# A change to a kernel

A Trainium2 kernel in Tile for eight cores. Each change is traced through the code before it is run; then its result is given, and at the end why.

## The inputs

From the reference program:

~~~python
D_MODEL = 1024
BATCH = 1
SEQ = 256
DEPTH = 2
CHUNK = 64
N_MIXERS = 2
NORM_EPS = 1e-6
ATTN_HEADS = 16
ATTN_KV_HEADS = 4
ATTN_HEAD_DIM = 64
ATTN_GROUP = ATTN_HEADS // ATTN_KV_HEADS
ATTN_WINDOW = 128
WINDOW_CHUNKS = ATTN_WINDOW // CHUNK
ROPE_THETA = 10000.0
ATTN_IN_DIM = (ATTN_HEADS + 2 * ATTN_KV_HEADS) * ATTN_HEAD_DIM
HGRN_HEADS = 8
HGRN_KEY_DIM = D_MODEL // HGRN_HEADS
HGRN_VAL_DIM = D_MODEL // HGRN_HEADS
HGRN_IN_DIM = 4 * D_MODEL
PEER_HEADS = 8
PEER_N_KEYS = 128
PEER_N_EXPERTS = PEER_N_KEYS * PEER_N_KEYS
PEER_TOPK = 16
PEER_QUERY_DIM = 256
PEER_HALF = PEER_QUERY_DIM // 2
PEER_BLOCK = 128
N_ATTN_LAYERS = (DEPTH + N_MIXERS - 1) // N_MIXERS
N_HGRN_LAYERS = DEPTH // N_MIXERS
kernel_name = "hybrid_swa_hgrn2_peer_trunk"
_drawn_inputs = setup_float32
def setup_float32(seed: int = 0) -> dict:
    key = jax.random.key(0)
    ks = jax.random.split(key, 16)
    f32 = jnp.float32
    nrm = lambda k, shape, scale: jax.random.normal(k, shape, f32) * scale
    return {
        'x': nrm(ks[0], (BATCH, SEQ, D_MODEL), 1.0),
        'mixer_norm': 1.0 + nrm(ks[1], (DEPTH, D_MODEL), 0.01),
        'attn_w_in': nrm(ks[2], (N_ATTN_LAYERS, D_MODEL, ATTN_IN_DIM), D_MODEL ** -0.5),
        'attn_sinks': nrm(ks[3], (N_ATTN_LAYERS, ATTN_HEADS), 0.5),
        'attn_w_out': nrm(ks[4], (N_ATTN_LAYERS, ATTN_HEADS * ATTN_HEAD_DIM, D_MODEL), (ATTN_HEADS * ATTN_HEAD_DIM) ** -0.5),
        'hgrn_w_in': nrm(ks[5], (N_HGRN_LAYERS, D_MODEL, HGRN_IN_DIM), D_MODEL ** -0.5),
        'hgrn_lb_raw': nrm(ks[6], (N_HGRN_LAYERS, HGRN_HEADS * HGRN_KEY_DIM), 0.5),
        'hgrn_out_norm': 1.0 + nrm(ks[7], (N_HGRN_LAYERS, HGRN_VAL_DIM), 0.01),
        'hgrn_w_out': nrm(ks[8], (N_HGRN_LAYERS, D_MODEL, D_MODEL), D_MODEL ** -0.5),
        'ffn_norm': 1.0 + nrm(ks[9], (DEPTH, D_MODEL), 0.01),
        'peer_w_q': nrm(ks[10], (DEPTH, D_MODEL, PEER_HEADS * PEER_QUERY_DIM), D_MODEL ** -0.5),
        'peer_sub_keys': nrm(ks[11], (DEPTH, PEER_HEADS, 2, PEER_N_KEYS, PEER_HALF), PEER_HALF ** -0.5),
        'peer_u': nrm(ks[12], (DEPTH, PEER_N_EXPERTS, D_MODEL), D_MODEL ** -0.5),
        'peer_v': nrm(ks[13], (DEPTH, PEER_N_EXPERTS, D_MODEL), D_MODEL ** -0.5),
        'final_norm': 1.0 + nrm(ks[14], (D_MODEL,), 0.01),
    }
def setup_float32(seed=0):
    import zlib
    import numpy as np
    out = dict(_drawn_inputs(seed))
    spreads = {}
    factors = {'mixer_norm': 6.552,
     'attn_sinks': 8.0,
     'hgrn_out_norm': 42.442,
     'ffn_norm': 25.16,
     'peer_sub_keys': 2.669,
     'peer_u': 2.932,
     'final_norm': 33.047}
    for name, (base, spread) in spreads.items():
        noise = np.random.default_rng([zlib.crc32(name.encode()), seed]).standard_normal(out[name].shape)
        drawn = base * np.exp(spread * noise) if base else spread * noise
        out[name] = __import__('jax').numpy.asarray(drawn.astype(out[name].dtype))
    for name, factor in factors.items():
        out[name] = (out[name] * factor).astype(out[name].dtype)
    return out
def setup_inputs():
    return {k: jnp.asarray(v).astype(jnp.bfloat16) for k, v in setup_float32(0).items()}
~~~

## The kernel

This version passes the check below. Parts that the changes do not touch are left out, as marked.

~~~python
import numpy as np
import ml_dtypes
from concourse import mybir
import concourse.bass as bass
BF = mybir.dt.bfloat16
F32 = mybir.dt.float32
U16 = mybir.dt.uint16
U32 = mybir.dt.uint32
AF = mybir.ActivationFunctionType
OP = mybir.AluOpType
# ... lines 11 to 16 stand in the diff
def _tables():
    p = np.arange(128)
    bf = ml_dtypes.bfloat16
    ident = np.eye(128)
    iota = np.broadcast_to(np.arange(128)[None, :], (128, 128))
    grid = np.broadcast_to(np.repeat(np.arange(16), 16)[None, :], (128, 256))
    stack = (p[:, None] % 32 == np.arange(32)[None, :]).astype(np.float64)
    blk = (p[:, None] // 32 == np.arange(4)[None, :]).astype(np.float64)
    ones = np.ones((128, 128))
    cb = np.concatenate([ident, iota, grid, stack, blk, ones], 1).astype(bf)
    pos = np.arange(256, dtype=np.float64)
    inv = 10000.0 ** (-np.arange(0, 64, 2, dtype=np.float64) / 64)
    ang = (pos.astype(np.float32)[:, None] * inv.astype(np.float32)[None, :]).astype(np.float64)
    cos = np.concatenate([np.cos(ang), np.cos(ang)], 1).reshape(2, 128, 64).transpose(1, 0, 2).reshape(128, 128)
    sin = np.concatenate([-np.sin(ang), np.sin(ang)], 1).reshape(2, 128, 64).transpose(1, 0, 2).reshape(128, 128)
    cf = np.concatenate([ident, cos, sin], 1).astype(np.float32)
    s = p[:, None]
    t = p[None, :]
    m = []
    for l in range(7):
# ... lines 37 to 52 stand in the diff
            n = cc.remote_dma_broadcast_einops(dst, src, remote_sem=recv, **kw)
            cc.wait_inc(recv, n, acquire=[dst])
    def a2a(dst, src):
        exchange(dst, src, rearrange="R p S f -> S p R f")
# ... lines 57 to 62 stand in the diff
    pt = es.enter_context(tc.psum_pool(name="pt", bufs=2))
    def bank(shape, dt=F32):
        return ps.tile(shape, dt, name="bank", tag="bank")
# ... lines 66 to 71 stand in the diff
    identb = cb[:, 0:128]
    iota = cb[:, 128:256]
    grid = cb[:, 256:512].rearrange("p (i k) -> p i k", i=16)
    stack = cb[:, 512:544]
    blk = cb[:, 544:548]
    onesb = cb[:, 548:676]
    identf = cf[:, 0:128]
# ... lines 79 to 84 stand in the diff
    kT = pp.tile([128, 2, 2, 128], BF, name="kT")
    iotaT = pp.tile([128, 128, 16], BF, name="iotaT")
    ap_ = ExitStack()
    at = ap_.enter_context(tc.sbuf_pool(name="at", bufs=1))
    xn_ = at.tile([128, 2, 1024], BF, name="xnat")
    w = at.tile([128, 8, 256], BF, name="w")
    sk = at.tile([128, 2], BF, name="sk")
    Y.dma_start(out=cb[:], in_=cb_d[:])
    xv = ins["x"][0].rearrange("(j p) d -> p j d", p=128)
    Y.dma_start(out=xn_[:, 0], in_=xv[:, 0])
    Y.dma_start(out=xn_[:, 1], in_=xv[:, 1])
    Y.dma_start(out=gr[0:16, :], in_=ins["mixer_norm"].rearrange("l (k p) -> (l k) p", p=128))
    Y.dma_start(out=gr[16:32, :], in_=ins["ffn_norm"].rearrange("l (k p) -> (l k) p", p=128))
    Y.dma_start(out=gr[32:40, :], in_=ins["final_norm"].rearrange("(k p) -> k p", p=128))
    Y.dma_start(out=gr[40:41, :], in_=ins["hgrn_out_norm"][:, :])
    wv_ = ins["attn_w_in"][0].rearrange("(k p) c -> p k c", p=128)
    kvh = pid // 2
    Y.dma_start(out=w[:, :, 0:128], in_=wv_[:, :, bass.ds(pid * 128, 128)])
    Y.dma_start(out=w[:, :, 128:192], in_=wv_[:, :, bass.ds(kvh * 64 + 1024, 64)])
    Y.dma_start(out=w[:, :, 192:256], in_=wv_[:, :, bass.ds(kvh * 64 + 1280, 64)])
    Y.dma_start(out=cf[:], in_=cf_d[:])
    Y.dma_start(out=sk[:], in_=ins["attn_sinks"][0:1, bass.ds(pid * 2, 2)].partition_broadcast(128))
    G.tensor_copy(iotaT[:], iota.unsqueeze(2).broadcast_to([128, 128, 16]))
    def gate(dst, ev):
        S.copy(dst, ev)
    def load_wq(l, ev=None):
        t = pp.tile([128, 8, 256], BF, name=f"wq{l}", tag="wq")
        if ev is not None:
            gate(t[0:1, 0, 0:1], ev)
        Y.dma_start(out=t[:], in_=ins["peer_w_q"][l].rearrange("(k p) c -> p k c", p=128)[:, :, bass.ds(pid * 256, 256)])
        return t
    def load_keys(l, ev=None):
        kn = pp.tile([128, 2, 128], BF, name="kn", tag="kn")
        if ev is not None:
            gate(kn[0:1, 0, 0:1], ev)
        Y.dma_start(out=kn[:], in_=ins["peer_sub_keys"][l, bass.ds(pid, 1)].rearrange("h c k d -> k (h c) d"))
        return kn
    def turn_keys(l, kn):
        b = pt.tile([128, 2, 128], BF, name="tb", tag="tb")
        for i in range(2):
            T.transpose(b[:, i], kn[:, i], identb)
        V.tensor_copy(kT[:, l], b[:])
    def load_wo(dst, w_, ev=None):
        wv = w_.rearrange("(k p) c -> p k c", p=128)
        for k in range(0, 8, 2):
# ... lines 130 to 159 stand in the diff
            vts[l][c] = t
    load_wo(wo, ins["attn_w_out"][0])
    gb = pt.tile([128, 41], BF, name="tb", tag="tb")
    T.transpose(gb[:], gr[:], identb[0:41, 0:41])
    V.tensor_copy(gT[:], gb[:])
    g_mix = [gT[:, 0:8], gT[:, 8:16]]
    g_ffn = [gT[:, 16:24], gT[:, 24:32]]
    g_fin = gT[:, 32:40]
    g_hg = gT[:, 40:41]
    xT = at.tile([128, 8, 256], BF, name="xT")
    for j in range(2):
        b = pt.tile([128, 8, 128], BF, name="tb", tag="tb")
        for k in range(8):
            T.transpose(b[:, k], xn_[:, j, k * 128 : (k + 1) * 128], identb)
        if j == 0:
            V.tensor_copy(xT[:, :, 0:128], b[:])
        else:
            S.copy(xT[:, :, 128:256], b[:])
# ... lines 178 to 180 left out
    for j in range(2):
        S.activation(sq[:], xn_[:, j], AF.Square, accum_out=ssq[:, j : j + 1])
    S.activation(rs[:], ssq[:], AF.Ln, scale=1.0 / 1024, bias=eps[:])
    S.activation(rs[:], rs[:], AF.Exp, scale=-0.5)
    whi = at.tile([128, 8, 256], BF, name="whi")
    wlo = at.tile([128, 8, 256], BF, name="wlo")
    for k in range(8):
        V.tensor_scalar(whi[:, k], w[:, k], g_mix[0][:, k : k + 1], None, OP.mult)
    for k in range(8):
        V.scalar_tensor_tensor(wlo[:, k], w[:, k], g_mix[0][:, k : k + 1], whi[:, k], OP.mult, OP.subtract)
    xo = pp.tile([128, 8, 32], BF, name="xo")
    V.tensor_copy(xo[:], xT[:, :, bass.ds(pid * 32, 32)])
    qkv = bank([128, 2, 256])
    for j in range(2):
        for k in range(8):
            for i, ww in enumerate((whi, wlo)):
                T.matmul(qkv[:, j], xT[:, k, j * 128 : (j + 1) * 128], ww[:, k], start=(k == 0 and i == 0), stop=(k == 7 and i == 1))
    cosr = at.tile([128, 2, 64], F32, name="cosr")
    sinr = at.tile([128, 2, 64], F32, name="sinr")
    rsb = rs[:].unsqueeze(2).broadcast_to([128, 2, 64])
    V.tensor_tensor(cosr[:], cosT, rsb, OP.mult)
    V.tensor_tensor(sinr[:], sinT, rsb, OP.mult)
# ... lines 203 to 206 left out
    V.tensor_tensor(A[:], qk4, cosr[:].unsqueeze(2).broadcast_to([128, 2, 3, 64]), OP.mult)
    for o, i in ((0, 32), (32, 0)):
        V.tensor_tensor(B[:, :, :, o : o + 32], qk4[:, :, :, i : i + 32], sinr[:, :, o : o + 32].unsqueeze(2).broadcast_to([128, 2, 3, 32]), OP.mult)
    V.tensor_tensor(C[:, :, 0:3], A[:], B[:], OP.add)
    G.tensor_tensor(C[:, :, 3], A[:, :, 2], B[:, :, 2], OP.add)
    v32 = at.tile([128, 2, 64], F32, name="v32")
    V.tensor_tensor(v32[:], qkv[:, :, 192:256], rsb, OP.mult)
    vw = at.tile([128, 2, 2, 2, 64], BF, name="vw")
    G.memset(vw[64:128, :, 1, 0, :], 0.0)
    G.tensor_copy(vw[:, 0, 0], v32[:])
    G.tensor_tensor(vw[:, 1, 0], v32[:], vw[:, 0, 0], OP.subtract)
    for i in range(2):
        G.tensor_copy(vw[0:64, i, 1], vw[0:64, i, 0])
        G.tensor_copy(vw[64:128, i, 1, 1], vw[64:128, i, 0, 0])
    TQ = bank([128, 2, 256])
    for j in range(2):
        for g in range(2):
            T.transpose(TQ[:, g, j * 128 : (j + 1) * 128], C[:, j, 2 * g : 2 * g + 2, :].rearrange("p h f -> p (h f)"), identf)
    qh = at.tile([128, 2, 256], BF, name="qh")
    ql = at.tile([128, 2, 256], BF, name="ql")
    S.copy(qh[:], TQ[:])
    V.tensor_tensor(ql[:], TQ[:], qh[:], OP.subtract)
    nsk = at.tile([128, 2], F32, name="nsk")
    V.tensor_scalar(nsk[:], sk[:], -1.0, None, OP.mult)
# ... lines 231 to 235 left out
    PT = bank([128, 4, 128])
    for hh in range(2):
        r = slice(64 * hh, 64 * hh + 64)
        sc = bank([128, 2, 128])
        V.memset(sc[0:64, 0, 64:128], NEG)
        for c in range(4):
            j, par = c // 2, c % 2
            o = slice(64 * par, 64 * par + 64)
            cs = slice(c * 64, c * 64 + 64)
            if par:
                pieces = [(slice(0, 128), slice((c - 1) * 64, (c + 1) * 64))]
            else:
                pieces = [(slice(0, 64), cs)]
                if c:
                    pieces.append((slice(64, 128), slice((c - 1) * 64, c * 64)))
            for oc, kc in pieces:
                for i, (a, b) in enumerate(((qh, qh), (qh, ql), (ql, qh))):
                    T.matmul(sc[o, j, oc], a[r, 0, cs], b[r, 1, kc], start=(i == 0), stop=(i == 2))
        V.tensor_reduce(mx[:, hh], sc[:], AX.X, OP.max)
        V.tensor_scalar(nm[:, hh], mx[:, hh], -0.125, nsk[:, hh : hh + 1], OP.mult, OP.min)
        V.tensor_scalar(se[:, hh], nm[:, hh], nsk[:, hh : hh + 1], None, OP.subtract)
        for j in range(2):
            S.activation(P[:, hh, j], sc[:, j], AF.Exp, scale=0.125, bias=nm[:, hh, j : j + 1], accum_out=den[:, hh, j : j + 1])
    S.activation(se[:], se[:], AF.Exp)
    V.tensor_tensor(den[:], den[:], se[:], OP.add)
    V.reciprocal(den[:], den[:])
    for hh in range(2):
        for j in range(2):
            V.tensor_scalar(P[:, hh, j], P[:, hh, j], den[:, hh, j : j + 1], None, OP.mult)
            T.transpose(PT[:, hh * 2 + j], P[:, hh, j], identf)
    ph = at.tile([128, 4, 128], BF, name="ph")
    pl = at.tile([128, 4, 128], BF, name="pl")
    S.copy(ph[:], PT[:])
    V.tensor_tensor(pl[:], PT[:], ph[:], OP.subtract)
    oT = bank([128, 256])
    for hh in range(2):
        for c in range(4):
            j, par = c // 2, c % 2
            vv = vw[:, :, 1 - par, j]
            src = slice(64 * par, 64 * par + 64)
            for i, (a, b) in enumerate(((0, ph), (0, pl), (1, ph))):
                T.matmul(oT[64 * hh : 64 * hh + 64, c * 64 : c * 64 + 64], vv[:, a], b[:, hh * 2 + j, src], start=(i == 0), stop=(i == 2))
    osb = at.tile([128, 8, 32], F32, name="osb")
    V.tensor_copy(osb[:], oT[:].rearrange("p (s t) -> p s t", s=8))
    orc = pp.tile([128, 8, 32], F32, name="orc")
    a2a(orc[:], osb[:])
# ... lines 282 to 288 stand in the diff
        if hi_lo:
            oh = pp.tile([128, 8, 2, 32], BF, name="oh")
            S.copy(oh[:, :, 0], rc)
            V.tensor_tensor(oh[:, :, 1], rc, oh[:, :, 0], OP.subtract)
            r = lambda k: oh[:, k].rearrange("p a t -> p (a t)")
        else:
            r = lambda k: rc[:, k]
        po = bank([128, 8, n * 32])
        for d in range(8):
            for k in range(8):
                T.matmul(po[:, d], wo_cur[0][:, k, d * 128 : (d + 1) * 128], r(k), start=(k == 0), stop=(k == 7))
        return po
    wo_cur = [wo]
    po = proj_out(orc[:], True)
    V.tensor_tensor(h[:], xo[:], po[:, :, 0:32], OP.add)
    V.tensor_tensor(h[:], h[:], po[:, :, 32:64], OP.add)
    def norm(pool, gain):
# ... lines 306 to 311 stand in the diff
        for k in range(8):
            T.matmul(ss[:], onesb, hs[:, k], start=(k == 0), stop=(k == 7))
        S.activation(rb[:], ss[:], AF.Ln, scale=1.0 / 1024, bias=eps[:])
        S.activation(rb[:], rb[:], AF.Exp, scale=-0.5)
# ... lines 316 to 326 stand in the diff
            xf = norm(pe, g_ffn[l])
            xb = pe.tile([128, 8, 32], BF, name="xb")
            S.copy(xb[:], xf[:])
            xa = pe.tile([128, 8, 256], BF, name="xa")
            parts = [xa]
            if l == 0:
                xlo = pe.tile([128, 8, 32], BF, name="xlo")
                V.tensor_tensor(xlo[:], xf[:], xb[:], OP.subtract)
                xl = pe.tile([128, 8, 256], BF, name="xl")
                parts.append(xl)
                with tc.collective(replica_groups=RG, shared_outs=[xa[:], xl[:]], sems=2) as cc:
                    ns = []
                    for sem, dst, src in zip(cc.sems, (xa, xl), (xb, xlo)):
                        ns.append(cc.remote_dma_broadcast_einops(dst[:], src[:].rearrange("p k t -> p (k t)"), remote_sem=sem, repeat="R p f -> S p R f"))
                    for sem, dst, n in zip(cc.sems, (xa, xl), ns):
# ... lines 342 to 347 stand in the diff
            q2 = pe.tile([128, 2, 2, 8, 16], BF, name="q2")
            qps = [bank([128, 256]) for _ in range(2)]
            for i, xx in enumerate(parts):
                xv_ = xx[:].rearrange("p r (k t) -> p r k t", k=8)
                for c in range(2):
                    for k in range(8):
                        T.matmul(qps[c][:], wqt[:, k, c * 128 : (c + 1) * 128], xv_[:, :, k], start=(i == 0 and k == 0), stop=(i == len(parts) - 1 and k == 7))
            for c in range(2):
                qv = qps[c][:].rearrange("p (r h t) -> p h r t", r=8, h=2)
                S.copy(q1[:, c], qv)
                if l == 0:
                    V.tensor_tensor(q2[:, c], qv, q1[:, c], OP.subtract)
            lists = []
            gds = []
            sv, si, ss_, Ls, lrs, cvs = {}, {}, {}, {}, {}, {}
            act = pe.tile([128, 8, 16, 32], BF, name="act")
            def scores(hf):
                sp = bank([128, 2, 128])
                qq = (q1, q2) if l == 0 else (q1,)
                for c in range(2):
                    for i, q in enumerate(qq):
# ... lines 369 to 422 stand in the diff
                    T.matmul(lp[:, q], am[:, hf, q], identb, start=True, stop=True)
                lsb = pe.tile([128, 8, 3, 16], BF, name="lsb", bufs=2)
                S.copy(lsb[:].rearrange("p r q t -> p q r t"), lp[:].rearrange("p q (r t) -> p q r t", r=8))
                lrs[hf] = pe.tile([128, 8, 48], BF, name="lr", bufs=2)
                a2a(lrs[hf][:], lsb[:].rearrange("p r q t -> p r (q t)"))
            def onehots(hf):
                lr = lrs[hf]
                lq = bank([128, 48])
                for r in range(8):
                    T.matmul(lq[:], identb, lr[:, r], start=(r == 0), stop=(r == 7))
                ls = pe.tile([128, 3, 16], BF, name="ls", bufs=2)
                V.tensor_copy(ls[:].rearrange("p q t -> p (q t)"), lq[:])
                bc_ = lambda q: ls[:, q].unsqueeze(1).broadcast_to([128, 128, 16])
                bt = pe.tile([128, 128, 16], BF, name="bt")
                a_ = pe.tile([128, 128, 16], BF, name="a_")
                V.tensor_tensor(a_[:], iotaT[:], bc_(1), OP.is_equal)
                V.tensor_tensor(a_[:], a_[:], bc_(0), OP.mult)
                V.tensor_tensor(bt[:], iotaT[:], bc_(2), OP.is_equal)
                return bt, a_
            def gates(hf, bt, a_):
                g = pe.tile([128, 8, 16, 16], BF, name="g")
                for t4 in range(0, 16, 4):
                    b = bank([128, 4, 128])
                    for i in range(4):
# ... lines 447 to 453 stand in the diff
                gd = pe.tile([128, 8, 16, 16], BF, name="gd", bufs=2)
                a2a(gd[:].rearrange("p r i t -> p r (i t)"), g[:].rearrange("p s i t -> p s (i t)"))
                return gd
            def acts(*units):
                for u in units:
                    e = 2 * u
                    b = bank([128, 2, 256])
                    for i in range(2):
                        for k in range(8):
                            T.matmul(b[:, i], uT[:, e + i, k], xr[:, :, k], start=(k == 0), stop=(k == 7))
                    S.activation(act[:, :, e : e + 2].rearrange("p r e t -> p e r t"), b[:].rearrange("p e (r t) -> p e r t", r=8), AF.Gelu)
            def gated(hf, gd):
                H = pe.tile([128, 8, 16, 16], BF, name="H", bufs=2)
                V.tensor_tensor(H[:].rearrange("p r i t -> p (r i) t"), gd[:].rearrange("p r i t -> p (r i) t"), act[:, :, :, hf * 16 : hf * 16 + 16].rearrange("p r i t -> p (r i) t"), OP.mult)
                pv = pe.tile([128, 8, 8, 16], BF, name="pv")
                return H, pv
            def down(dh, H, pv):
                b = bank([128, 4, 128])
                for d in range(4):
                    col = (dh * 4 + d) * 128
                    for e in range(16):
                        T.matmul(b[:, d], vt[e // 2][:, e % 2, col : col + 128], H[:, :, e, :], start=(e == 0), stop=(e == 15))
# ... lines 476 to 479 left out
                else:
                    S.copy(ov, iv)
            def send_out(pv):
                rv = pe.tile([128, 8, 128], BF, name="rv", bufs=2)
                a2a(rv[:], pv[:].rearrange("p s d t -> p s (d t)"))
                return rv
            def add_out(hf, rv):
                sm = bank([128, 8, 16])
                for r in range(8):
                    T.matmul(sm[:], identb, rv[:, r], start=(r == 0), stop=(r == 7))
                hv = h[:, :, hf * 16 : hf * 16 + 16]
                V.tensor_tensor(hv, hv, sm[:], OP.add)
# ... lines 492 to 508 stand in the diff
            hook("g0", gd0[0:1, 0, 0, 0:1])
            o1 = onehots(1)
            hook("lists1", lrs[1][0:1, 0, 0:1])
            down(0, H0, pv0)
            gd1 = gates(1, *o1)
            down(1, H0, pv0)
            rv0 = send_out(pv0)
            H1, pv1 = gated(1, gd1)
            hook("g1", gd1[0:1, 0, 0, 0:1])
# ... lines 518 to 522 left out
    nxt = {}
    def load_wh(qs, ev):
        for q in qs:
            gate(wh[0:1, 0, q, 0:1], ev)
            Y.dma_start(out=wh[:, :, q], in_=whv[:, :, q, bass.ds(pid * 128, 128)])
    def hook0(name, ev):
        if name == "gather":
            load_v(0, range(3, 8), ev)
        elif name == "lists0":
            load_wh((1, 0), ev)
        elif name == "lists1":
# ... lines 534 to 550 stand in the diff
        xb = hp.tile([128, 8, 32], BF, name="xb")
# ... lines 552 to 643 stand in the diff
        V.tensor_copy(yb[:], xf[:])
        yt = pt.tile([32, 8, 128], BF, name="tb", tag="tb")
        for k in range(8):
            T.transpose(yt[:, k], yb[:, k], identb)
        ys = fp.tile([32, 1024], BF, name="ys")
        V.tensor_copy(ys[:], yt[:].rearrange("p k d -> p (k d)"))
        ya = fp.tile([32, 8, 1024], BF, name="ya")
        gather(ya[:], ys[:])
        Y.dma_start(out=out[0].rearrange("(r t) d -> t r d", r=8), in_=ya[:])
    es.close()
~~~

## The check

Each version is built for the chip and then run in the instruction-level simulator with its race detector on. The run must end, and the outputs must be finite and agree with the reference within bounds. A version can fail by a data race, a semaphore race, a deadlock, NaN or inf, wrong values, a read of memory that it has not written, or a refusal by the build. The simulator fills memory that was never written with NaN and refuses most reads of bytes that still belong to an earlier tile. Tile gives a tile its slot at its first write; tiles of one tag take their slots in the order in which the code first writes them, while other ready work may be reordered; a deadlock over slots is found when the kernel is built.

## Change 1, to the kernel above

~~~diff
--- before.py
+++ after.py
@@ -11,6 +11,7 @@
 AX = mybir.AxisListType
 RG = [list(range(8))]
 NEG = -1.0e30
+LNEXP = "natural_log_exp_and_others"
 def input_shard_spec():
     e = ("core_a", "core_b", "hbm")
     return {"peer_u": (None, e, None), "peer_v": (None, e, None)}
@@ -37,16 +38,25 @@
         m.append(((s >> (l + 1)) == (t >> (l + 1))) & (((s >> l) & 1) == 0) & (((t >> l) & 1) == 1))
     m.append(s == t)
     cm = np.stack(m, 1).reshape(128, 8 * 128).astype(np.uint16)
-    return np.ascontiguousarray(cb), np.ascontiguousarray(cf), np.ascontiguousarray(cm)
+    d = []
+    for l in range(7):
+        n = 1 << l
+        same = (s >> (l + 1)) == (t >> (l + 1))
+        first = ((t >> l) & 1) == 0
+        mid = (t >> (l + 1) << (l + 1)) + n
+        d.append(same & np.where(first, (s > t) & (s < mid), (s >= mid) & (s <= t)))
+    cd = np.stack(d + [s > t, d[6], s <= t], 1).reshape(128, 10 * 128).astype(bf)
+    return np.ascontiguousarray(cb), np.ascontiguousarray(cf), np.ascontiguousarray(cm), np.ascontiguousarray(cd)
 def kernel(tc, ins, outs):
     nc = tc.nc
     out = outs[0]
     pid = nc.partition_id()
     V, S, G, T, Y = nc.vector, nc.scalar, nc.gpsimd, nc.tensor, nc.sync
-    cbn, cfn, cmn = _tables()
+    cbn, cfn, cmn, cdn = _tables()
     cb_d = nc.inline_tensor(cbn, name="tab_bf")
     cf_d = nc.inline_tensor(cfn, name="tab_f32")
     cm_d = nc.inline_tensor(cmn, name="tab_mask")
+    cd_d = nc.inline_tensor(cdn, name="tab_span")
     def exchange(dst, src, **kw):
         with tc.collective(replica_groups=RG, shared_outs=[dst], sems=1) as cc:
             (recv,) = cc.sems
@@ -57,6 +67,7 @@
     def gather(dst, src):
         exchange(dst, src, repeat="R p f -> S p R f")
     from contextlib import ExitStack
+    ENG = {mybir.EngineType.PE, mybir.EngineType.Activation, mybir.EngineType.DVE}
     es = ExitStack()
     pp = es.enter_context(tc.sbuf_pool(name="pp", bufs=1))
     ps = es.enter_context(tc.psum_pool(name="ps", bufs=6))
@@ -66,6 +77,7 @@
     cb = pp.tile([128, 676], BF, name="cb")
     cf = pp.tile([128, 384], F32, name="cf")
     cm = pp.tile([128, 8, 128], U16, name="cm")
+    cd = pp.tile([128, 10, 128], BF, name="cd")
     gr = pp.tile([41, 128], BF, name="gr")
     gT = pp.tile([128, 41], F32, name="gT")
     eps = pp.tile([128, 1], F32, name="eps")
@@ -79,6 +91,7 @@
     cosT = cf[:, 128:256].rearrange("p (j f) -> p j f", j=2)
     sinT = cf[:, 256:384].rearrange("p (j f) -> p j f", j=2)
     V.memset(eps[:], 1e-6)
+    S.preload_act_table_set(LNEXP)
     wo = pp.tile([128, 8, 1024], BF, name="wo0", tag="wo")
     wh = pp.tile([128, 8, 4, 128], BF, name="wh")
     h = pp.tile([128, 8, 32], F32, name="h")
@@ -130,30 +143,30 @@
             if ev is not None:
                 gate(dst[0:1, k, 0:1], ev)
             Y.dma_start(out=dst[:, k : k + 2], in_=wv[:, k : k + 2])
-    uTs = {}
+    uTs, raws = {}, {}
     def load_u(l, cs, ev=None):
-        if l not in uTs:
-            uTs[l] = pp.tile([128, 16, 8, 128], BF, name=f"uT{l}", tag="uT")
-        uT = uTs[l]
         uv = ins["peer_u"][l].rearrange("(e p) d -> p e d", p=128)
         for c in cs:
-            raw = pp.tile([128, 2, 1024], BF, name="raw", tag="raw", bufs=3)
+            raw = raws[l, c] = pp.tile([128, 2, 1024], BF, name="raw", tag="raw", bufs=4)
             if ev is not None:
                 gate(raw[0:1, 0, 0:1], ev)
             Y.dma_start(out=raw[:], in_=uv[:, 2 * c : 2 * c + 2])
-            for e in range(2):
-                b = pt.tile([128, 8, 128], BF, name="tb", tag="tb")
-                for i in range(8):
-                    T.transpose(b[:, i], raw[:, e, i * 128 : (i + 1) * 128], identb)
-                if e == 0:
-                    S.copy(uT[:, 2 * c + e], b[:])
-                else:
-                    V.tensor_copy(uT[:, 2 * c + e], b[:])
+    def turn_u(l, es):
+        if l not in uTs:
+            uTs[l] = pp.tile([128, 16, 8, 128], BF, name=f"uT{l}", tag="uT")
+        for e in es:
+            b = pt.tile([128, 8, 128], BF, name="tb", tag="tb")
+            for i in range(8):
+                T.transpose(b[:, i], raws[l, e // 2][:, e % 2, i * 128 : (i + 1) * 128], identb)
+            if e % 2 == 0:
+                S.copy(uTs[l][:, e], b[:])
+            else:
+                V.tensor_copy(uTs[l][:, e], b[:])
     vts = {0: {}, 1: {}}
     def load_v(l, cs, ev=None):
         vv = ins["peer_v"][l].rearrange("(e p) d -> p e d", p=128)
         for c in cs:
-            t = pp.tile([128, 2, 1024], BF, name=f"vt{l}{c}", tag="vt", bufs=12)
+            t = pp.tile([128, 2, 1024], BF, name=f"vt{l}{c}", tag="vt", bufs=11)
             if ev is not None:
                 gate(t[0:1, 0, 0:1], ev)
             Y.dma_start(out=t[:], in_=vv[:, 2 * c : 2 * c + 2])
@@ -282,7 +295,9 @@
     ap_.close()
     turn_keys(0, load_keys(0))
     wq0 = load_wq(0)
-    load_u(0, range(8))
+    for c in range(8):
+        load_u(0, [c])
+        turn_u(0, [2 * c, 2 * c + 1])
     load_v(0, range(0, 3), orc[0:1, 0, 0:1])
     def proj_out(rc, hi_lo):
         n = 2 if hi_lo else 1
@@ -306,6 +321,7 @@
         hs = pool.tile([128, 8, 32], BF, name="hs")
         hg = pool.tile([128, 8, 32], F32, name="hg")
         rb = pool.tile([128, 32], F32, name="rb")
+        S.preload_act_table_set(LNEXP)
         S.activation(hs[:], h[:], AF.Square)
         V.tensor_tensor(hg[:], h[:], gain.unsqueeze(2).broadcast_to([128, 8, 32]), OP.mult)
         ss = bank([128, 32])
@@ -316,11 +332,11 @@
         xf = pool.tile([128, 8, 32], F32, name="xf")
         V.tensor_tensor(xf[:], hg[:], rb[:].unsqueeze(1).broadcast_to([128, 8, 32]), OP.mult)
         return xf
-    def peer(l, wqt, hook):
-        with tc.manual_schedule(engines={mybir.EngineType.PE, mybir.EngineType.Activation, mybir.EngineType.DVE}):
-            peer_body(l, wqt, hook)
-    def peer_body(l, wqt, hook):
-        uT, vt = uTs[l], vts[l]
+    def peer(l, wqt, hook, pre=lambda: None):
+        with tc.manual_schedule(engines=ENG):
+            peer_body(l, wqt, hook, pre)
+    def peer_body(l, wqt, hook, pre=lambda: None):
+        vt = vts[l]
         with tc.sbuf_pool(name=f"pe{l}", bufs=1, reuse_waits="tile") as pe:
             am = pe.tile([128, 2, 3, 128], BF, name="am")
             V.memset(am[:], 0.0)
@@ -342,6 +358,8 @@
                         cc.wait_inc(sem, n, acquire=[dst[:]])
             else:
                 gather(xa[:], xb[:].rearrange("p k t -> p (k t)"))
+            pre()
+            uT = uTs[l]
             hook("gather", parts[-1][0:1, 0, 0:1])
             xr = xa[:].rearrange("p r (k t) -> p r k t", k=8)
             q1 = pe.tile([128, 2, 2, 8, 16], BF, name="q1")
@@ -369,54 +387,67 @@
                         T.matmul(sp[:, c], q[:, c, hf].rearrange("p r t -> p (r t)"), kT[:, l, c], start=(i == 0), stop=(i == len(qq) - 1))
                 ss_[hf] = pe.tile([128, 2, 128], F32, name="s", bufs=2)
                 S.copy(ss_[hf][:], sp[:])
+            def run(ops):
+                for f in ops:
+                    f()
+            def weave(a, b):
+                r = []
+                for i in range(max(len(a), len(b))):
+                    r += a[i : i + 1] + b[i : i + 1]
+                return r
             def top1(hf):
                 s = ss_[hf]
-                sv[hf] = pe.tile([128, 2, 16], F32, name="sv", bufs=2)
-                si[hf] = pe.tile([128, 2, 16], U16, name="si", bufs=2)
-                tmp = pe.tile([128, 128], F32, name="tmp", bufs=2)
-                for c in range(2):
-                    V.max(sv[hf][:, c, 0:8], s[:, c])
-                    V.match_replace(tmp[:], sv[hf][:, c, 0:8], s[:, c], -3.0e38)
-                    V.max(sv[hf][:, c, 8:16], tmp[:])
-                    V.max_index(si[hf][:, c, 0:8], sv[hf][:, c, 0:8], s[:, c])
-                    V.max_index(si[hf][:, c, 8:16], sv[hf][:, c, 8:16], tmp[:])
+                v = sv[hf] = pe.tile([128, 2, 16], F32, name="sv", bufs=2)
+                ix = si[hf] = pe.tile([128, 2, 16], U16, name="si", bufs=2)
+                tmp = pe.tile([128, 2, 128], F32, name="tmp", bufs=2)
+                cc = lambda f: [lambda c=c: f(c) for c in range(2)]
+                return (
+                    cc(lambda c: V.max(v[:, c, 0:8], s[:, c]))
+                    + cc(lambda c: V.match_replace(tmp[:, c], v[:, c, 0:8], s[:, c], -3.0e38))
+                    + cc(lambda c: V.max(v[:, c, 8:16], tmp[:, c]))
+                    + cc(lambda c: V.max_index(ix[:, c, 0:8], v[:, c, 0:8], s[:, c]))
+                    + cc(lambda c: V.max_index(ix[:, c, 8:16], v[:, c, 8:16], tmp[:, c]))
+                )
             def top2(hf):
-                sif = pe.tile([128, 2, 16], BF, name="sif", bufs=2)
-                V.tensor_copy(sif[:], si[hf][:])
                 v = sv[hf]
-                cand = pe.tile([128, 136], F32, name="cand", bufs=2)
-                V.tensor_scalar(cand[:, 0:16], v[:, 1], v[:, 0, 0:1], None, OP.add)
-                V.tensor_tensor(cand[:, 16:136].rearrange("p (a b) -> p a b", b=8), v[:, 0, 1:16].unsqueeze(2).broadcast_to([128, 15, 8]), v[:, 1, 0:8].unsqueeze(1).broadcast_to([128, 15, 8]), OP.add)
-                ctmp = pe.tile([128, 136], F32, name="ctmp", bufs=2)
-                cv = pe.tile([128, 16], F32, name="cv", bufs=2)
-                ci = pe.tile([128, 16], U16, name="ci", bufs=2)
-                ncv = pe.tile([128, 1], F32, name="ncv", bufs=2)
-                z = pe.tile([128, 1], F32, name="z", bufs=2)
-                L = pe.tile([128, 3, 16], F32, name="L", bufs=2)
-                V.max(cv[:, 0:8], cand[:])
-                V.tensor_scalar(ncv[:], cv[:, 0:1], -1.0, None, OP.mult)
-                V.match_replace(ctmp[:], cv[:, 0:8], cand[:], -3.0e38)
-                V.max(cv[:, 8:16], ctmp[:])
-                S.activation(L[:, 0], cv[:], AF.Exp, bias=ncv[:], accum_out=z[:])
-                V.max_index(ci[:, 0:8], cv[:, 0:8], cand[:])
-                V.max_index(ci[:, 8:16], cv[:, 8:16], ctmp[:])
-                ij = pe.tile([128, 2, 16], U16, name="ij", bufs=2)
-                ijb = pe.tile([128, 2, 16], BF, name="ijb", bufs=2)
-                jb = pe.tile([128, 2, 16], BF, name="jb", bufs=2)
-                V.tensor_scalar(ij[:, 0], ci[:], 3, None, OP.logical_shift_right)
-                V.tensor_scalar(ij[:, 1], ci[:], 7, None, OP.bitwise_and)
-                V.tensor_copy(jb[:], ij[:])
-                V.tensor_scalar(ijb[:, 0], jb[:, 0], -1.0, 0.0, OP.add, OP.max)
-                V.tensor_scalar(ijb[:, 1], jb[:, 0], 1.0, 8.0, OP.is_equal, OP.mult)
-                V.tensor_tensor(ijb[:, 1], ijb[:, 1], jb[:, 1], OP.add)
-                eq = pe.tile([128, 2, 16, 16], BF, name="eq")
-                V.tensor_tensor(eq[:], grid.unsqueeze(1).broadcast_to([128, 2, 16, 16]), ijb[:].unsqueeze(2).broadcast_to([128, 2, 16, 16]), OP.is_equal)
-                pr = pe.tile([128, 2, 16, 16], BF, name="pr")
-                V.tensor_tensor(pr[:], eq[:], sif[:].unsqueeze(3).broadcast_to([128, 2, 16, 16]), OP.mult)
-                V.tensor_reduce(L[:, 1:3], pr[:].rearrange("p c i k -> p c k i"), AX.X, OP.add)
-                V.reciprocal(z[:], z[:])
-                V.tensor_scalar(L[:, 0], L[:, 0], z[:], None, OP.mult)
-                V.tensor_copy(am[:, hf, :, bass.ds(pid * 16, 16)], L[:])
+                t = lambda shape, dt, name, bufs=2: pe.tile(shape, dt, name=name, bufs=bufs)
+                sif = t([128, 2, 16], BF, "sif")
+                cand = t([128, 136], F32, "cand")
+                ctmp = t([128, 136], F32, "ctmp")
+                cv = t([128, 16], F32, "cv")
+                ci = t([128, 16], U16, "ci")
+                ncv = t([128, 1], F32, "ncv")
+                z = t([128, 1], F32, "z")
+                L = t([128, 3, 16], F32, "L")
+                ij = t([128, 2, 16], U16, "ij")
+                ijb = t([128, 2, 16], BF, "ijb")
+                jb = t([128, 2, 16], BF, "jb")
+                eq = t([128, 2, 16, 16], BF, "eq", 1)
+                pr = t([128, 2, 16, 16], BF, "pr", 1)
+                return [
+                    lambda: V.tensor_scalar(cand[:, 0:16], v[:, 1], v[:, 0, 0:1], None, OP.add),
+                    lambda: V.tensor_tensor(cand[:, 16:136].rearrange("p (a b) -> p a b", b=8), v[:, 0, 1:16].unsqueeze(2).broadcast_to([128, 15, 8]), v[:, 1, 0:8].unsqueeze(1).broadcast_to([128, 15, 8]), OP.add),
+                    lambda: V.max(cv[:, 0:8], cand[:]),
+                    lambda: V.match_replace(ctmp[:], cv[:, 0:8], cand[:], -3.0e38),
+                    lambda: V.tensor_scalar(ncv[:], cv[:, 0:1], -1.0, None, OP.mult),
+                    lambda: V.max(cv[:, 8:16], ctmp[:]),
+                    lambda: V.max_index(ci[:, 0:8], cv[:, 0:8], cand[:]),
+                    lambda: S.activation(L[:, 0], cv[:], AF.Exp, bias=ncv[:], accum_out=z[:]),
+                    lambda: V.max_index(ci[:, 8:16], cv[:, 8:16], ctmp[:]),
+                    lambda: V.tensor_copy(sif[:], si[hf][:]),
+                    lambda: V.tensor_scalar(ij[:, 0], ci[:], 3, None, OP.logical_shift_right),
+                    lambda: V.tensor_scalar(ij[:, 1], ci[:], 7, None, OP.bitwise_and),
+                    lambda: V.tensor_copy(jb[:], ij[:]),
+                    lambda: V.tensor_scalar(ijb[:, 0], jb[:, 0], -1.0, 0.0, OP.add, OP.max),
+                    lambda: V.tensor_scalar(ijb[:, 1], jb[:, 0], 1.0, 8.0, OP.is_equal, OP.mult),
+                    lambda: V.tensor_tensor(ijb[:, 1], ijb[:, 1], jb[:, 1], OP.add),
+                    lambda: V.tensor_tensor(eq[:], grid.unsqueeze(1).broadcast_to([128, 2, 16, 16]), ijb[:].unsqueeze(2).broadcast_to([128, 2, 16, 16]), OP.is_equal),
+                    lambda: V.tensor_tensor(pr[:], eq[:], sif[:].unsqueeze(3).broadcast_to([128, 2, 16, 16]), OP.mult),
+                    lambda: V.reciprocal(z[:], z[:]),
+                    lambda: V.tensor_reduce(L[:, 1:3], pr[:].rearrange("p c i k -> p c k i"), AX.X, OP.add),
+                    lambda: V.tensor_scalar(L[:, 0], L[:, 0], z[:], None, OP.mult),
+                    lambda: V.tensor_copy(am[:, hf, :, bass.ds(pid * 16, 16)], L[:]),
+                ]
             def send_lists(hf):
                 lp = bank([128, 3, 128])
                 for q in range(3):
@@ -447,7 +478,7 @@
                         T.matmul(b[:, i], bt[:, :, t4 + i], a_[:, :, t4 + i], start=True, stop=True)
                     ov = g[:].rearrange("p s i t -> p (s i) t")[:, :, t4 : t4 + 4]
                     iv = b[:].rearrange("p t i -> p i t")
-                    if t4 % 8 == 0:
+                    if t4 % 8 == 0 or hf == 0:
                         S.copy(ov, iv)
                     else:
                         V.tensor_copy(ov, iv)
@@ -492,17 +523,19 @@
             scores(0)
             scores(1)
             acts(0, 1)
-            top1(0)
-            top2(0)
+            run(top1(0))
+            run(weave(top2(0), top1(1)))
             acts(2, 3)
             send_lists(0)
-            top1(1)
+            t2 = top2(1)
             acts(4)
+            run(t2[:10])
             o0 = onehots(0)
             hook("lists0", lrs[0][0:1, 0, 0:1])
             acts(5, 6)
+            run(t2[10:16])
             gd0 = gates(0, *o0)
-            top2(1)
+            run(t2[16:])
             acts(7)
             send_lists(1)
             H0, pv0 = gated(0, gd0)
@@ -534,17 +567,21 @@
             load_wh((3, 2), ev)
             gate(cm[0:1, 0, 0:1], ev)
             Y.dma_start(out=cm[:], in_=cm_d[:].rearrange("p (l t) -> p l t", l=8))
+            gate(cd[0:1, 0, 0:1], ev)
+            Y.dma_start(out=cd[:], in_=cd_d[:].rearrange("p (l t) -> p l t", l=10))
         elif name == "g0":
             nxt["wo"] = pp.tile([128, 8, 1024], BF, name="wo1", tag="wo")
             load_wo(nxt["wo"], ins["hgrn_w_out"][0], ev)
         elif name == "g1":
-            load_v(1, range(0, 4), ev)
+            load_v(1, range(0, 3), ev)
+            load_u(1, range(0, 4), ev)
             nxt["kn"] = load_keys(1, ev)
             nxt["wq"] = load_wq(1, ev)
     peer(0, wq0, hook0)
     wo1 = nxt["wo"]
     wq1 = nxt["wq"]
-    turn_keys(1, nxt["kn"])
+    ms = ExitStack()
+    ms.enter_context(tc.manual_schedule(engines=ENG))
     orc2 = pp.tile([128, 8, 32], BF, name="orc2")
     with tc.sbuf_pool(name="hg", bufs=1, reuse_waits="tile") as hp:
         xf = norm(hp, g_mix[1])
@@ -552,92 +589,133 @@
         V.tensor_copy(xb[:], xf[:])
         xa = hp.tile([128, 8, 256], BF, name="xa")
         gather(xa[:], xb[:].rearrange("p k t -> p (k t)"))
+        Sm = hp.tile([128, 2, 128], BF, name="Sm")
+        V.memset(Sm[:], 0.0)
+        turn_keys(1, nxt["kn"])
+        turn_u(1, range(0, 4))
         xr = xa[:].rearrange("p r (k t) -> p r k t", k=8)
-        load_u(1, range(0, 8), xa[0:1, 0, 0:1])
-        load_v(1, range(4, 8), xa[0:1, 0, 0:1])
-        fq = bank([128, 2, 256])
-        gp = bank([128, 2, 256])
-        for dst, q in ((fq[:, 0], 1), (fq[:, 1], 0), (gp[:, 0], 3), (gp[:, 1], 2)):
+        pf, pq, pi, pg = [bank([128, 256]) for _ in range(4)]
+        for dst, q in ((pf, 1), (pq, 0), (pi, 2), (pg, 3)):
             for k in range(8):
-                T.matmul(dst, wh[:, k, q], xr[:, :, k], start=(k == 0), stop=(k == 7))
-        vT = hp.tile([128, 256], BF, name="vT")
-        S.copy(vT[:], gp[:, 1])
+                T.matmul(dst[:], wh[:, k, q], xr[:, :, k], start=(k == 0), stop=(k == 7))
+        ev = xa[0:1, 0, 0:1]
+        load_u(1, range(4, 6), ev)
+        load_v(1, range(3, 8), ev)
+        f32t = lambda name: hp.tile([128, 256], F32, name=name)
+        bft = lambda name: hp.tile([128, 256], BF, name=name)
+        def absv(dst, src):
+            S.activation(dst[:], src[:], AF.Abs)
+        def softplus(dst, src):
+            S.activation(dst[:], src[:], AF.Exp, scale=-1.0)
+            S.activation(dst[:], dst[:], AF.Ln, bias=1.0)
+        def logsig(dst, x, sp_):
+            V.scalar_tensor_tensor(dst[:], x[:], 0.0, sp_[:], OP.min, OP.subtract)
+        af, lf = f32t("af"), f32t("lf")
+        absv(af, pf)
+        softplus(af, af)
+        logsig(lf, pf, af)
+        lh = hp.tile([128, 2, 256], BF, name="lh")
+        V.tensor_copy(lh[:, 0], lf[:])
+        V.tensor_tensor(lh[:, 1], lf[:], lh[:, 0], OP.subtract)
+        lt = pt.tile([128, 2, 2, 128], BF, name="tb", tag="tb")
+        for i in range(2):
+            for j in range(2):
+                T.transpose(lt[:, i, j], lh[:, i, j * 128 : (j + 1) * 128], identb)
+        lT = hp.tile([128, 2, 2, 128], BF, name="lT")
+        V.tensor_copy(lT[:], lt[:])
+        aq, lq = f32t("aq"), f32t("lq")
+        absv(aq, pq)
+        softplus(aq, aq)
+        logsig(lq, pq, aq)
+        kk = f32t("kk")
+        V.tensor_tensor(kk[:], lf[:], pf[:], OP.subtract)
+        kb, qb = bft("kb"), bft("qb")
+        S.activation(lq[:], lq[:], AF.Exp)
+        S.activation(kb[:], kk[:], AF.Exp)
+        V.tensor_tensor(qb[:], pq[:], lq[:], OP.mult)
+        vT = bft("vT")
+        E = hp.tile([128, 8, 256], BF, name="E")
+        zq = hp.tile([128, 8, 256], BF, name="zq")
+        zk = hp.tile([128, 8, 256], BF, name="zk")
+        S7 = hp.tile([128, 128], BF, name="S7")
+        def span(a):
+            b = bank([128, 2, 2, 128])
+            for j in range(2):
+                m = cd[:, 8:10] if a == 3 and j == 1 else cd[:, 2 * a : 2 * a + 2]
+                for i in range(2):
+                    T.matmul(b[:, :, j], lT[:, i, j], m, start=(i == 0), stop=(i == 1))
+            S.activation(E[:, 2 * a : 2 * a + 2].rearrange("p l t -> p (l t)"), b[:].rearrange("p l j t -> p (l j t)"), AF.Exp)
+        def scaled(a):
+            for z, w_ in ((zk, kb), (zq, qb)):
+                V.tensor_tensor(z[:, 2 * a : 2 * a + 2], E[:, 2 * a : 2 * a + 2], w_[:].unsqueeze(1).broadcast_to([128, 2, 256]), OP.mult)
+        def pairs(a):
+            b = bank([128, 2, 2, 128])
+            for i in range(2):
+                l = 2 * a + i
+                lhs = zk[:, l] if l < 7 else kb[:]
+                rhs = zq[:, l] if l < 7 else qb[:]
+                for j in range(2):
+                    js = slice(j * 128, (j + 1) * 128)
+                    T.matmul(b[:, i, j], lhs[:, js], rhs[:, js], start=True, stop=True)
+            return b
+        def take(a, b):
+            for i in range(2):
+                V.copy_predicated(Sm[:], cm[:, 2 * a + i].unsqueeze(1).broadcast_to([128, 2, 128]), b[:, i])
+        span(3)
+        span(2)
+        S.copy(vT[:], pi[:])
+        scaled(3)
+        span(1)
+        b3 = pairs(3)
+        b7 = bank([128, 128])
+        T.matmul(b7[:], zk[:, 7, 0:128], zq[:, 7, 128:256], start=True, stop=True)
+        scaled(2)
+        take(3, b3)
+        span(0)
+        b2 = pairs(2)
+        S.copy(S7[:], b7[:])
         vp = pt.tile([128, 2, 128], BF, name="tb", tag="tb")
         for j in range(2):
             T.transpose(vp[:, j], vT[:, j * 128 : (j + 1) * 128], identb)
+        scaled(1)
+        take(2, b2)
+        b1 = pairs(1)
         vb = hp.tile([128, 2, 128], BF, name="vb")
-        V.tensor_copy(vb[:], vp[:])
-        ex = hp.tile([128, 3, 256], F32, name="ex")
-        ls = hp.tile([128, 3, 256], F32, name="ls")
-        S.activation(ex[:, 0:2], fq[:], AF.Abs)
-        S.activation(ex[:, 2], gp[:, 0], AF.Abs)
-        S.activation(ex[:], ex[:], AF.Exp, scale=-1.0)
-        S.activation(ex[:], ex[:], AF.Ln, bias=1.0)
-        V.scalar_tensor_tensor(ls[:, 0:2], fq[:], 0.0, ex[:, 0:2], OP.min, OP.subtract)
-        V.scalar_tensor_tensor(ls[:, 2], gp[:, 0], 0.0, ex[:, 2], OP.min, OP.subtract)
-        one = hp.tile([128, 256], F32, name="one")
-        G.memset(one[:], 1.0)
-        bc = hp.tile([128, 256], F32, name="bc")
-        V.tensor_tensor_scan(bc[:], one[:], ls[:, 0], 0.0, OP.mult, OP.add)
-        kk = hp.tile([128, 256], F32, name="kk")
-        kb = hp.tile([128, 256], BF, name="kb")
-        qb = hp.tile([128, 256], BF, name="qb")
-        sgg = hp.tile([128, 256], F32, name="sgg")
-        V.tensor_tensor(kk[:], ls[:, 0], fq[:, 0], OP.subtract)
-        S.activation(kb[:], kk[:], AF.Exp)
-        S.activation(ls[:, 1:3], ls[:, 1:3], AF.Exp)
-        V.tensor_tensor(qb[:], fq[:, 1], ls[:, 1], OP.mult)
-        V.scalar_tensor_tensor(sgg[:], gp[:, 0], g_hg, ls[:, 2], OP.mult, OP.mult)
-        D = hp.tile([128, 8, 256], F32, name="D")
-        for l in range(8):
-            n = 1 << l
-            bv = bc[:].rearrange("p (b w) -> p b w", w=2 * n)
-            dv = D[:, l].rearrange("p (b w) -> p b w", w=2 * n)
-            eng = V if l % 2 else G
-            mid = bv[:, :, n - 1 : n].broadcast_to([128, 128 // n, n])
-            eng.tensor_tensor(dv[:, :, 0:n], mid, bv[:, :, 0:n], OP.subtract)
-            eng.tensor_tensor(dv[:, :, n:], bv[:, :, n:], mid, OP.subtract)
-        E = hp.tile([128, 8, 256], BF, name="E")
-        S.activation(E[:], D[:], AF.Exp)
-        zq = hp.tile([128, 8, 256], BF, name="zq")
-        zk = hp.tile([128, 8, 256], BF, name="zk")
-        V.tensor_tensor(zq[:], E[:], qb[:].unsqueeze(1).broadcast_to([128, 8, 256]), OP.mult)
-        V.tensor_tensor(zk[:], E[:], kb[:].unsqueeze(1).broadcast_to([128, 8, 256]), OP.mult)
-        Sm = hp.tile([128, 2, 128], BF, name="Sm")
-        S7 = hp.tile([128, 128], BF, name="S7")
-        G.memset(Sm[:], 0.0)
-        for l in range(0, 8, 2):
-            b = bank([128, 2, 2, 128])
-            for i in range(2):
-                lhs = zk[:, l + i] if l + i < 7 else kb[:]
-                rhs = zq[:, l + i] if l + i < 7 else qb[:]
-                for j in range(2):
-                    js = slice(j * 128, (j + 1) * 128)
-                    T.matmul(b[:, i, j], lhs[:, js], rhs[:, js], start=True, stop=True)
-                V.copy_predicated(Sm[:], cm[:, l + i].unsqueeze(1).broadcast_to([128, 2, 128]), b[:, i])
-        b7 = bank([128, 128])
-        T.matmul(b7[:], zk[:, 7, 0:128], zq[:, 7, 128:256], start=True, stop=True)
-        S.copy(S7[:], b7[:])
+        S.copy(vb[:], vp[:])
+        ag, lg = f32t("ag"), f32t("lg")
+        absv(ag, pg)
+        softplus(ag, ag)
+        scaled(0)
+        take(1, b1)
+        b0 = pairs(0)
+        logsig(lg, pg, ag)
+        S.activation(lg[:], lg[:], AF.Exp)
+        take(0, b0)
         o = bank([128, 256])
-        T.matmul(o[:, 0:128], vb[:, 0], Sm[:, 0], start=True, stop=True)
         T.matmul(o[:, 128:256], vb[:, 0], S7[:], start=True, stop=False)
         T.matmul(o[:, 128:256], vb[:, 1], Sm[:, 1], start=False, stop=True)
-        os_ = hp.tile([128, 256], BF, name="os_")
+        T.matmul(o[:, 0:128], vb[:, 0], Sm[:, 0], start=True, stop=True)
+        os_ = bft("os_")
         S.activation(os_[:], o[:], AF.Square)
+        sgg = f32t("sgg")
+        V.scalar_tensor_tensor(sgg[:], pg[:], g_hg, lg[:], OP.mult, OP.mult)
+        og = f32t("og")
+        V.tensor_tensor(og[:], o[:], sgg[:], OP.mult)
         ss = bank([128, 256])
         T.matmul(ss[:], onesb, os_[:], start=True, stop=True)
-        rb = hp.tile([128, 256], F32, name="rb2")
+        rb = f32t("rb2")
         S.activation(rb[:], ss[:], AF.Ln, scale=1.0 / 128, bias=eps[:])
         S.activation(rb[:], rb[:], AF.Exp, scale=-0.5)
-        og = hp.tile([128, 256], F32, name="og")
-        V.tensor_tensor(og[:], o[:], sgg[:], OP.mult)
         ob = hp.tile([128, 8, 32], BF, name="ob")
         V.tensor_tensor(ob[:].rearrange("p s t -> p (s t)"), og[:], rb[:], OP.mult)
         a2a(orc2[:], ob[:])
+        turn_u(1, range(4, 8))
+        load_u(1, range(6, 8))
     wo_cur[0] = wo1
     po = proj_out(orc2[:], False)
     V.tensor_tensor(h[:], h[:], po[:], OP.add)
-    peer(1, wq1, lambda name, ev: None)
+    ms.close()
+    peer(1, wq1, lambda name, ev: None, pre=lambda: turn_u(1, range(8, 16)))
     with tc.sbuf_pool(name="fin", bufs=1, reuse_waits="tile") as fp:
         xf = norm(fp, g_fin)
         yb = fp.tile([128, 8, 32], BF, name="yb")
~~~

### Trace

1. Hunks in order.
- `LNEXP`: a string.
- `_tables`: fourth table, 128 x 1280 bf16, into `cd`.
- `ENG`, the `cd` tile (2560 B), and `S.preload_act_table_set(LNEXP)`, also in `norm`.
- `load_u` split into DMA (`raws`, tag `raw`, bufs 3 to 4) and `turn_u` (tags `tb`, `uT`); `vt` bufs 12 to 11.
- The layer-0 loop pairs load and turn; `peer` gains `pre`; `uT` is bound after the gather.
- `top1`/`top2` become op lists; `tmp` doubles; the schedule is rewoven; `gates` uses ACT for half 0.
- `hook0` loads `cd`, `vt` 0..2 and raw 0..3 of layer 1.
- The HGRN body is manually scheduled; the scan becomes matmuls with `cd`; PSUM tags `bank` (6) and `tb` (2).
- The tail: late turns and loads, `ms.close()`, and `pre` for layer 1.

2. Table. In `mid = (t >> (l + 1) << (l + 1)) + n` the shifts are parenthesised before the add. Level 0, t=0: mid=1, s in (0,1) is empty, exponent 0; the old form gave bc[0]-bc[0]=0. t=1: s=1 only, old bc[1]-bc[0]. Level 6, t=10: s 11..63, old bc[63]-bc[10]. Level 7 spans 256: the first half wants s>t up to 127, the second s from 128 to t. Slots are 0..6, 7 = `s > t`, 8 = `d[6]`, 9 = `s <= t`. For a=3, j=0 takes 6:8 and j=1 takes 8:10, both (level 6, level 7). The numbers equal the old `D`.

3. `lT`. `lh` holds lf as bf16 high plus remainder, [channel, time]. Four transposes write `lt`, 2x2x128 bf16 = 1024 B, unit step and even runs, so each transposed pair fills an aligned word. `T.matmul(b[:, :, j], lT[:, i, j], m, ...)` contracts time s and gives [channel, 2, 128]. `b` is 2048 B, one bank. Does start at j=1 harm j=0? The Trainium skill's PSUM page says `first_mm` clears bits over the bank, not data; the j=0 group has ended by then. No loss. The hi/lo residue is about 2^-17 of each term with fp32 sums, smaller than the bf16 rounding of `E`.

4. Formulas. `softplus(af, af)` gives ln(1+exp(-|x|)), and `logsig` gives min(x,0) minus it. `kk` = lf-pf, as before. `qb` = pq times exp(lq), and `sgg` uses pg, g_hg and exp(lg), as before. Each V op has at most one PSUM tensor input (`pf`, `pq`, `pg`, `o`). The exponent input is at most 0, so no inf. `af` is written by `absv` before its in-place use.

5. `Sm`. `V.memset(Sm[:], 0.0)` precedes every `take` on V. Order 3,2,1,0 replaces 0..3; masks are levels 0..6 plus the diagonal, disjoint, so order is immaterial. Level 7 in `pairs(3)` uses `kb`, `qb`; `zk[:, 7]` and `zq[:, 7]` come from `scaled(3)` before `b7`. `o[:, 128:256]` closes its two-matmul group before `o[:, 0:128]` starts, so the bank-wide bit clear is harmless.

6. Does the `bank` tag deadlock on six slots with in-order PE? First writes: ss, pf, pq, pi, pg, span3, span2, span1, b3, b7, span0, b2, b1, b0, o, ss. `pg` is read until `sgg`, after `o`. A strict ring of six would put span0 on pg's slot and stall. Slots, however, come from a pool of free ones, taken at first write. At span0, pf is released by `kk`, pq by `qb`, pi by `S.copy(vT[:], pi[:])`, and span3 to span1 by their exps. Only pg, b3 and b7 need be live, and b3 is released by `take(3, b3)`. Live count stays under six through b0 and o, so only ring allocation would bite; the stated rule is a free pool.

7. `tb`, two slots: keys, four turns, `lt`, `vp`, four turns. Each is copied out by V or S just after its transposes, and none waits on later work.

8. `raw`, four slots. Layer 0 loads and turns c=0..7 in pairs, so all four come free. `g1` gates c=0..3 into four slots. `turn_u(1, range(0, 4))` uses c=0,1 and frees two; c=4,5 are gated afterwards. `turn_u(1, range(4, 8))` uses c=2,3; c=6,7 follow. `pre` turns e=8..15 from c=4..7. Every gate on ACT waits only on earlier PE transposes. The last two loads have no gate; their first write is the DMA on Y, which waits on the earlier transposes.

9. `vt`, eleven: layer 0 holds 8 and `g1` adds 3. The five in the HGRN body need layer-0 slots, whose last readers are `down` matmuls in peer 0, earlier on PE. `uT1` is first written after all `acts` of layer 0. All 16 slices are written (0..3, 4..7, 8..15) before layer 1's `acts`. `uT = uTs[l]` follows `pre()`.

10. Top-k lists. `weave(top2(0), top1(1))` builds `top2(0)` from `sv[0]`, already set; `top1(1)` then sets `sv[1]`, `si[1]` before `t2 = top2(1)`. In the list, ncv follows the first max, the exp follows the second, `sif` precedes `pr`, the reciprocal follows z, and L[:,0] is scaled before the copy to `am`. Cuts at 10 and 16 keep order, and `t2[16:]` ends before `send_lists(1)`. `tmp[:, c]` separates the halves.

11. Space, near the limit, in bytes with small tiles rounded to 32.
- pp: cb 1376, cf 1536, cm 2048, cd 2560, gr 256, gT 192, eps 32, wo 16384, wh 8192, h 1024, kT 1024, iotaT 4096, wq 4096, kn 512, raw 16384, uT 32768, vt 45056, xo 512, orc 1024, oh 1024, orc2 512 = 140608.
- pe0: am 1536, norm 2688, xb 512, xa 4096, xlo 512, xl 4096, q1+q2 2048, act 8192, s 2048, sv+si 384, tmp 2048, small top2 tiles 3392 (cand and ctmp 2176 of it), eq+pr 2048, lsb+lr 3072, ls 192, bt+a_ 8192, g 4096, gd 8192, H 8192, pv 2048, rv 4096 = 71680.
- Total 212288 against about 212,800 (about 208 KiB): about 500 B remain. It fits, narrowly; twelve `vt` buffers would not have. The HGRN pool is well below pe0.

12. New reads. `cd` is gated and loaded in the `lists1` hook, before `span`. `kT[:, 1]` is written by `turn_keys(1, ...)` before peer 1. The removed G work (`one`, `D`, `Sm`) leaves no reader behind. `preload_act_table_set` has no visible definition; the Trainium skill does not say what that call accepts. Loading a set ahead changes no data, provided each later function gets its own set.

13. Weighing: no fault follows from the printed lines. The riskiest new access is span0's bank while `pg` stays live; it closes because slots come from a free pool and `S.copy(vT[:], pi[:])`, `kk` and `qb` have released three. The residual risks are the margin of about 500 B and that slot rule. The forecast is a pass.

Verdict before the run: it passes the check (chance of passing: 80 in 100).

### Result

The version passed the check.

## Why change 1 passed

A near version deadlocked:

~~~text
concourse.bass_interp.DeadlockException: Deadlock detected!
Tile raw_1560 (needed by I-1561, InstTensorCopy from kernel.py::122) is waiting for a slot of tag 'raw' (without tag= or offset=, a tile's tag is its name) of pool 'pp' (bufs=4); all of that tag's slots are held by raw_1268, raw_1271, raw_1554, raw_1557.
If the tiles on a line above must be live at the same time, raise bufs= for their tag or give some of them another tag.
Core 0, ins I-1562, InstDMACopy from kernel.py::153 deadlocked waiting for instruction I-1561, InstTensorCopy from kernel.py::122 to complete in instruction I-1562
[cut]
~~~

From that version to this one:

~~~diff
--- before.py
+++ after.py
@@ -600,5 +600,5 @@
                 T.matmul(dst[:], wh[:, k, q], xr[:, :, k], start=(k == 0), stop=(k == 7))
         ev = xa[0:1, 0, 0:1]
-        load_u(1, range(4, 8), ev)
+        load_u(1, range(4, 6), ev)
         load_v(1, range(3, 8), ev)
         f32t = lambda name: hp.tile([128, 256], F32, name=name)
@@ -711,4 +711,5 @@
         a2a(orc2[:], ob[:])
         turn_u(1, range(4, 8))
+        load_u(1, range(6, 8))
     wo_cur[0] = wo1
     po = proj_out(orc2[:], False)
~~~

The near version broke at tag `raw`, with `bufs=4`. The `g1` hook fills four slots with layer 1's c=0 to 3. `turn_u(1, range(0, 4))` reads c=0 and 1 and frees two; c=4 and 5 take them. Slots 2 and 3 are freed only by the second turn, `turn_u(1, range(4, 8))`, which the code writes after `a2a(orc2[:], ob[:])`.

The near version asked for c=4 to 7 at once. Its message shows the third request, `raw_1560`, waiting while `raw_1268, raw_1271, raw_1554, raw_1557` hold all slots: likely c=2, 3 and then 4, 5. The blocked I-1561 is an `InstTensorCopy`, likely the `gate` copy on ACT, and the DMA I-1562 waits for it. ACT is in `manual_schedule`, so its later work likely stood behind that copy, and the transposes that would free c=2 and 3 come after PE work needing those ACT results.

Here `load_u(1, range(4, 6), ev)` asks only for the two free slots. `load_u(1, range(6, 8))` follows the second turn and passes no `ev`, so no ACT copy waits; the first write is the DMA. `pre` then turns c=4 to 7. The rule, that a tile takes its slot at its first write and a tag has `bufs` slots, comes from the message and the check's text.

On a chip. No chip run of this version is shown, and a pass in the simulator leaves that open.

The trace in hindsight. The forecast was right. Step 8 decided it, walking the four `raw` slots and noting that the last two loads carry no gate. One statement there is false: "Every gate on ACT waits only on earlier PE transposes"; `gate(raw[0:1, 0, 0:1], ev)` also reads `ev`, so the gates of c=4 and 5 wait for the gathered `xa`. The rest of the step holds. Step 11's sums recount to 140608 + 71680 = 212288, leaving about 500 bytes, though tiles in left-out lines were not considered. The pass settles the doubts on space, the `bank` slots and `preload_act_table_set` for the build and simulator.

To carry over. When a load is split from the step that consumes its buffer under a manual schedule, count slots at each first write and check that a gate on an ordered engine never needs a slot whose last reader depends on that engine's later work.
